# A change to a kernel

A Trainium2 kernel in raw Bass. Each change is traced through the code before it is run; then its result is given, and at the end why.

## The inputs

From the reference program:

~~~python
D_MODEL = 1024
BATCH = 1
SEQ = 256
DEPTH = 2
N_MIXERS = 2
MIX_WIDTH = D_MODEL
MEM_TOKENS = 256
MEM_HEADS = 4
MEM_WIDTH = MIX_WIDTH // 4
MEM_HEAD_DIM = MEM_WIDTH // MEM_HEADS
MAIN_WIDTH = MIX_WIDTH - MEM_WIDTH
ML_HEADS = 4
ML_HEAD_DIM = MAIN_WIDTH // ML_HEADS
ML_CHUNK = 64
CONV_WIDTH = 4
MLA_HEADS = 6
MLA_NOPE = 128
MLA_ROPE = 64
MLA_QK = MLA_NOPE + MLA_ROPE
MLA_V = MAIN_WIDTH // MLA_HEADS
Q_LORA = 384
KV_LORA = 128
ROPE_THETA = 10000.0
Q_BLOCK = 128
D_FF = 3584
N_EXPERTS = 8
TOP_K = 2
EPS = 1e-6
ML_IN = 4 * MAIN_WIDTH + 2 * ML_HEADS + MEM_WIDTH
MLA_IN = Q_LORA + KV_LORA + MLA_ROPE + MEM_WIDTH
kernel_name = "hybrid_mlstm_mla_memory_moe"
_drawn_inputs = setup_inputs
def setup_inputs(seed: int = 0) -> dict:
    key = jax.random.key(seed)
    ks = iter(jax.random.split(key, 48))
    f32 = jnp.float32
    nrm = lambda shape, fan_in: jax.random.normal(next(ks), shape, f32) * fan_in ** -0.5
    gain = lambda n: 1.0 + 0.02 * jax.random.normal(next(ks), (n,), f32)
    x = jax.random.normal(next(ks), (BATCH, SEQ, D_MODEL), f32)
    mem = jax.random.normal(next(ks), (BATCH, MEM_TOKENS, D_MODEL), f32)
    offset = jax.random.randint(next(ks), (BATCH, 1), 0, 1024, dtype=jnp.int32)
    positions = offset + jnp.arange(SEQ, dtype=jnp.int32)[None, :]
    return {
        "x": x, "mem": mem, "positions": positions,
        "mem_norm": gain(D_MODEL), "w_mem_kv": nrm((D_MODEL, 2 * MEM_WIDTH), D_MODEL),
        "ln_mix0": gain(D_MODEL), "w_in0": nrm((D_MODEL, ML_IN), D_MODEL),
        "conv_w0": nrm((CONV_WIDTH, 2 * MAIN_WIDTH), CONV_WIDTH),
        "b_i0": 0.1 * jax.random.normal(next(ks), (ML_HEADS,), f32),
        "b_f0": 3.0 + 0.1 * jax.random.normal(next(ks), (ML_HEADS,), f32),
        "h_norm0": gain(ML_HEAD_DIM), "mq_norm0": gain(MEM_HEAD_DIM), "mk_norm0": gain(MEM_HEAD_DIM),
        "w_out0": nrm((MIX_WIDTH, D_MODEL), MIX_WIDTH),
        "ln_ffn0": gain(D_MODEL), "w_gate0": nrm((D_MODEL, D_FF), D_MODEL),
        "w_up0": nrm((D_MODEL, D_FF), D_MODEL), "w_down0": nrm((D_FF, D_MODEL), D_FF),
        "ln_mix1": gain(D_MODEL), "w_in1": nrm((D_MODEL, MLA_IN), D_MODEL),
        "cq_norm1": gain(Q_LORA), "ckv_norm1": gain(KV_LORA),
        "w_uq1": nrm((Q_LORA, MLA_HEADS * MLA_QK), Q_LORA),
        "w_ukv1": nrm((KV_LORA, MLA_HEADS * (MLA_NOPE + MLA_V)), KV_LORA),
        "q_norm1": gain(MLA_QK), "k_norm1": gain(MLA_QK),
        "mq_norm1": gain(MEM_HEAD_DIM), "mk_norm1": gain(MEM_HEAD_DIM),
        "w_out1": nrm((MIX_WIDTH, D_MODEL), MIX_WIDTH),
        "ln_ffn1": gain(D_MODEL), "w_router1": nrm((D_MODEL, N_EXPERTS), D_MODEL),
        "we_gate1": nrm((N_EXPERTS, D_MODEL, D_FF), D_MODEL),
        "we_up1": nrm((N_EXPERTS, D_MODEL, D_FF), D_MODEL),
        "we_down1": nrm((N_EXPERTS, D_FF, D_MODEL), D_FF),
    }
def setup_inputs(seed=0):
    import zlib
    import numpy as np
    out = dict(_drawn_inputs(seed))
    spreads = {}
    factors = {'mem_norm': 3.296,
     'b_i0': 64.0,
     'mq_norm0': 8.0,
     'mk_norm0': 4.388,
     'ln_mix1': 3.004,
     'cq_norm1': 4.691,
     'ckv_norm1': 3.122,
     'q_norm1': 2.763,
     'k_norm1': 4.873,
     'mq_norm1': 8.0,
     'mk_norm1': 8.0,
     'ln_ffn1': 4.959}
    for name, (base, spread) in spreads.items():
        noise = np.random.default_rng([zlib.crc32(name.encode()), seed]).standard_normal(out[name].shape)
        drawn = base * np.exp(spread * noise) if base else spread * noise
        out[name] = __import__('jax').numpy.asarray(drawn.astype(out[name].dtype))
    for name, factor in factors.items():
        out[name] = (out[name] * factor).astype(out[name].dtype)
    return out
~~~

## The kernel

This version passes the check below. Parts that the changes do not touch are left out, as marked.

~~~python
from contextlib import ExitStack
import concourse.bass as bass
from concourse import mybir
F32 = mybir.dt.float32
F32R = mybir.dt.float32r
I32 = mybir.dt.int32
ALU = mybir.AluOpType
ACT = mybir.ActivationFunctionType
AX = mybir.AxisListType.X
P = 128
EPS = 1e-6
ROPE_THETA = 10000.0
# ... lines 13 to 32 left out
):
    _, S, D = x.shape
    TB = S // P
    KD = D // P
# ... lines 37 to 44 left out
    TAPS = conv_w0.shape[0]
# ... lines 46 to 60 left out
    with ExitStack() as ctx:
        sem_of = {}
        def sem(name):
            if name not in sem_of:
                sem_of[name] = ctx.enter_context(nc.semaphore(name))
            return sem_of[name]
        def sb(name, shape, dt=F32, scope=ctx):
            return scope.enter_context(nc.sbuf_tensor(name, shape, dt))
        B = [ctx.enter_context(nc.psum_tensor(f"bank{i}", [P, 512], F32)) for i in range(8)]
# ... lines 70 to 73 left out
        xT_hi = sb("xT_hi", [P, KD, S], F32R)
        xT_lo = sb("xT_lo", [P, KD, S], F32R)
        xr = sb("xr", [P, TB, D])
        ident = sb("ident", [P, P])
        ones = sb("ones", [P, P])
        upto = sb("upto", [P, 2, P])
        before = sb("before", [P, P])
        negmask = sb("negmask", [P, 3, P])
        iota = sb("iota", [P, P])
        earlier = sb("earlier", [P, NE, NE])
        gain_rows = sb("gain_rows", [P, P])
        gains = sb("gains", [P, P])
        conv_rows = sb("conv_rows", [TAPS * QKB, P])
# ... lines 87 to 89 left out
        w_router = sb("w_router", [P, KD, NE])
# ... lines 91 to 110 left out
        convw = sb("convw", [P, TAPS * QKB])
# ... lines 112 to 114 left out
        with part:
# ... lines 116 to 125 left out
            qk_in = sb("qk_in", [P, 2, QB, S + TAPS - 1], scope=part)
# ... lines 127 to 171 left out
        wr_wide = hnorm_bc[:, 0:2 * KD * NE]
# ... lines 173 to 185 left out
        def k_halves(w, c0, n):
            v = w.rearrange("(j k p) n -> j p k n", j=2, p=P)
            return [add_chunk((KD // 2, n), v[j, :, :, c0:c0 + n]) for j in range(2)]
        C_MEM = k_halves(w_mem_kv, 0, 2 * MEMW)[0]
        C_GM = k_halves(w_in0, 4 * MAIN, 2 * LH + MEMW)[0]
        C_QK = len(chunks)
        for t in range(8):
            k_halves(w_in0, t * 384, 384)
        C_V = C_QK + 8
        C_OUT0 = len(chunks)
# ... lines 196 to 216 left out
        UP, DOWN = (KD // 2, FC), (2, D)
# ... lines 218 to 223 left out
        def raw_piece(c, shape, half):
            k0, nk = pieces_of(shape)[half]
            return view(raw, c % RAW_SLOTS, shape)[:, k0:k0 + nk, :]
# ... lines 227 to 231 left out
        xT = (xT_hi, xT_lo)
# ... lines 233 to 238 left out
        N_EARLY = 2 * KD
# ... lines 240 to 244 left out
        three_banks = lambda t, tb: B[(6, 4, 0, 6, 4, 6)[t - TILE_UKV] + tb]
        q2 = [scr[:, 0:4, :].rearrange("p a b -> p (a b)")[:, i * H12 * ROPE:(i + 1) * H12 * ROPE].rearrange(
            "p (t h a d) -> p t h a d", t=TB, h=AH, a=2) for i in range(2)]
        last_pair = scr[:, 4:6, :].rearrange("p a b -> p (a b)")
        q_squares = [None, (last_pair[:, 0:384], last_pair[:, 384:768]),
                     (c1[:, 1, 0:384], flat3(c2[:, :, :])[:, 0:384])]
        k_squares = kT[:, :, :].rearrange("p h s -> p (h s)")
        mq_squares = qT[:, :, :].rearrange("p h s -> p (h s)")[:, 0:TB * MEMW]
        k_r = c2[:, :, 0:ROPE]
        tile_bank = lambda t, tb: B[4 + 2 * (t % 2) + tb]
        def copied(t):
            return t + 1 if t <= TILE_OUT0 else t
        def shape_of(c):
            return sizes.get(c, UP)
        block = ctx.enter_context(nc.Block())
        @block.sync
        def _(sp):
            for t in range(TB):
                sp.dma_start(mem_rows[t], mem.rearrange("o (b p) d -> p (o b) d", p=P)[:, t, :]).then_inc(
                    sem(f"mem_here{t}"), 16)
            shape0, src0 = sizes[C_MEM], straight[C_MEM]
            for half, there in enumerate((sem("first_half_here"), raw_here[0])):
                k0, nk = pieces_of(shape0)[half]
                sp.dma_start(raw_piece(C_MEM, shape0, half), src0[:, k0:k0 + nk, :]).then_inc(there, 16)
# ... lines 269 to 301 left out
                def step(c, f, last=None, more=more):
                    for w in (gate, up):
                        for j in range(2):
                            fetch(c, UP, w(j, f), more)
                            c += 1
                    if last is not None:
                        for j in range(2):
                            fetch(c, DOWN, down(j, last), more)
                            c += 1
# ... lines 311 to 366 left out
        def _(pool):
            n = 0
            def step(ins):
                nonlocal n
                n += 1
                ins.then_inc(sem("pool_step"), 1)
# ... lines 373 to 379 left out
            fill(ident[:, :], 0.0, [[-1, P]], 0, 1, ALU.not_equal, 1.0)
# ... lines 381 to 396 left out
            step(pool.memset(qk_in[:, :, :, 0:TAPS - 1], 0.0))
# ... lines 398 to 448 left out
        def _(pe):
            def mm(o, a, b, start, stop, **kw):
                return pe.matmul(o, a, b, start=start, stop=stop, skip_group_check=True, **kw)
            def transpose_rows(src, nk, bank0=0, normed=None, after=None):
                for t in range(TB):
                    if after is not None:
                        pe.wait_ge(sem(after[0]), after[1] + t + 1)
                    if normed is not None:
                        pe.wait_ge(sem("rows_normed"), normed + t + 1)
                    for k in range(0, nk, 2):
                        for kk in (k, k + 1):
                            last = pe.transpose(B[bank0 + k // 2][:, (kk - k) * S + t * P:(kk - k) * S + (t + 1) * P],
                                                src(t, kk), ident[:, :])
                        if t == TB - 1:
                            last.then_inc(sem("xT_psum"), 1)
            def keep_busy(n, bank):
                for _ in range(n):
                    pe.transpose(B[bank][:, 0:P], ident[:, :], ident[:, :])
            tiles = [0]
            def columns(parts, n, bank, ready=None, between=None, rows_first=False, turn_order=(1, 2, 3, 4), inside=None,
# ... lines 469 to 475 left out
                for j, (c, shape, ks) in enumerate(parts):
                    if j == 1 and between:
                        between()
                    if rows_first and j == len(parts) - 1:
                        pe.wait_ge(lo_ready, 2 * c + 2)
                        for tb in range(TB):
                            for half, (k0, nk) in enumerate(pieces_of(shape)):
                                w = [split_piece(x, c, shape, half) for x in wS]
                                for i, k in enumerate(ks[k0:k0 + nk]):
# ... lines 485 to 489 left out
                                elif half == 1:
                                    last.then_inc(sem("first_rows"), 1)
                        continue
                    for half, (k0, nk) in enumerate(pieces_of(shape)):
                        if ready is not None:
                            pe.wait_ge(sem("xT_ready"), ready + turn_order[ks[k0] // 2])
                        pe.wait_ge(lo_ready, 2 * c + half + 1)
                        w = [split_piece(x, c, shape, half) for x in wS]
                        for i, k in enumerate(ks[k0:k0 + nk]):
# ... lines 499 to 531 left out
            def full(c, n):
                return [(c, (KD // 2, n), range(0, 4)), (c + 1, (KD // 2, n), range(4, 8))]
            pe.wait_ge(sem("ident_ready"), 1)
            keep_busy(12, 6)
            for t in range(TB):
                pe.wait_ge(sem(f"mem_here{t}"), 16)
                for k in range(KD):
                    last = pe.transpose(B[k // 2][:, (k % 2) * S + t * P:(k % 2) * S + (t + 1) * P],
                                        mem_rows[t][:, k * P:(k + 1) * P], ident[:, :])
                    if t == TB - 1 and k % 2:
                        last.then_inc(sem("xT_psum"), 1)
                if t == 0:
                    pe.wait_ge(sem("early_rows_here"), 16 * len(EARLY))
                    pe.transpose(B[4][:, 0:N_EARLY], gain_rows[0:N_EARLY, :], ident[0:N_EARLY, 0:N_EARLY]).then_inc(
                        sem("gains_psum"), 1)
            keep_busy(28, 5)
            def x_turned():
                pe.wait_ge(sem("gains_ready"), 1)
                transpose_rows(lambda t, k: xr[:, t, k * P:(k + 1) * P], KD, bank0=4, normed=0)
# ... lines 551 to 554 left out
            def rest_turned():
                pe.wait_ge(sem("rows_here"), 16 * N_ROW_DMAS)
                pe.transpose(B[2][:, 0:P], gain_rows[:, :], ident[:, :])
                pe.transpose(B[3][:, 0:TAPS * QKB], conv_rows[:, :], ident[0:TAPS * QKB, 0:TAPS * QKB]).then_inc(
                    sem("gains_psum"), 1)
            def gates_turned():
                pe.wait_ge(sem("tile_evacuated"), 1)
                for g in range(2):
                    for t in range(TB):
                        last = pe.transpose(B[6][0:LH, g * S + t * P:g * S + (t + 1) * P],
                                            gm[:, t, g * LH:(g + 1) * LH], ident[:, :])
                last.then_inc(sem("gates_psum"), 1)
                for pair in range(2):
                    for t in range(TB):
                        last = pe.transpose(B[7][:, pair * S + t * P:pair * S + (t + 1) * P],
                                            gm[:, t, 2 * LH + pair * P:2 * LH + (pair + 1) * P], ident[:, :])
                last.then_inc(sem("qmT_psum"), 1)
            def keys_turned():
                pe.wait_ge(sem("km_normed"), 1)
                for pair in range(2):
                    for t in range(TB):
                        last = pe.transpose(B[4][:, pair * S + t * P:pair * S + (t + 1) * P],
                                            km[:, t, pair * P:(pair + 1) * P], ident[:, :])
                last.then_inc(sem("kmT_psum"), 1)
            def peaks():
                pe.wait_ge(sem("gate_rows_ready"), 1)
                for g, row in enumerate((3, 5)):
                    for t in range(TB):
                        last = pe.transpose(B[5][:, (g * TB + t) * LH:(g * TB + t + 1) * LH],
                                            gr[:, row, t * P:(t + 1) * P], ident[0:LH, 0:LH])
# ... lines 585 to 589 left out
            for t in range(4):
# ... lines 591 to 594 left out
                for j in range(2):
                    c = C_QK + 2 * t + j
                    for half in range(2):
                        pe.wait_ge(lo_ready, 2 * c + half + 1)
                        w = [split_piece(x, c, (4, 384), half) for x in wS]
                        for q in range(QB):
                            dst = B[2 * (t % 2) + q // 2][:, (q % 2) * S:(q % 2 + 1) * S]
                            for i in range(2):
                                k = 4 * j + 2 * half + i
                                for a, b in TERMS:
                                    last = mm(dst, w[a][:, i, q * P:(q + 1) * P], xT[b][:, k, :],
                                              start=(k == 0 and q % 2 == 0 and (a, b) == (0, 0)),
                                              stop=(k == KD - 1 and (a, b) == TERMS[-1]))
# ... lines 608 to 625 left out
            def mem_turned(layer):
                for hd in range(MH):
                    pe.wait_ge(sem("mem_probs"), MH * layer + hd + 1)
                    for t in range(TB):
                        for mb in range(2):
                            last = pe.transpose(B[hd][:, (t * 2 + mb) * P:(t * 2 + mb + 1) * P],
                                                pm(t, hd)[:, mb * P:(mb + 1) * P], ident[:, :])
# ... lines 633 to 663 left out
                    mm(bank[:, S:S + LD + 1], decay[:, hd, P:S], vA[:, 0, hd, 0:LD + 1], True, False)
                    mm(bank[:, S:S + LD + 1], decay[:, hd, S:S + P], vA[:, 1, hd, 0:LD + 1], False, True).then_inc(
                        sem("mnum_psum"), 1)
            pe.wait_ge(sem("decay_exp"), LH)
            proj(full(C_V, 384), 384, between=lambda: mem_scores(0, kmTs_0))
            pe.wait_ge(sem("kmT_ready"), 1)
            proj(full(C_V + 2, 384), 384, between=lambda: mem_turned(0))
# ... lines 671 to 677 stand in the diff
                    last = pe.transpose(B[2 * t + k // 4][:, (k % 4) * P:(k % 4 + 1) * P], h[:, t, k * P:(k + 1) * P], ident[:, :])
                    if k % 4 == 3:
                        last.then_inc(sem("xT_psum"), 1)
            proj(full(C_OUT0, 512), 512, ready=8)
            proj(full(C_OUT0 + 2, 512), 512, ready=8, rows_first=True, inside=lambda: block_turned(0))
            def ffn_piece(c, j, which, tb):
                w = [split_piece(x, c + j // 2, UP, j % 2) for x in wS]
                for i in range(2):
                    k = 2 * j + i
                    for a, b in TERMS:
                        last = mm(B[2 * which + tb][:, :], xT[a][:, k, tb * P:(tb + 1) * P], w[b][:, i, :],
                                  start=(k == 0 and (a, b) == (0, 0)), stop=(k == KD - 1 and (a, b) == TERMS[-1]))
# ... lines 690 to 698 left out
            def act_turned(n):
                pe.wait_ge(sem("act_done"), n + 1)
                for q in range(FB):
                    for tb in range(TB):
                        last = pe.transpose(B[2 + q // 2][:, (q % 2) * S + tb * P:(q % 2) * S + (tb + 1) * P],
                                            act_f[:, tb * FC + q * P:tb * FC + (q + 1) * P], ident[:, :])
# ... lines 705 to 712 left out
                    for t in range(TB):
                        for half in range(2):
                            for a, b in TERMS:
                                last = mm(B[4 + 2 * t + half][:, :], aT[a][:, j, t * P:(t + 1) * P],
                                          w[b][:, 0, half * 512:(half + 1) * 512],
                                          start=(start and j == 0 and (a, b) == (0, 0)), stop=False)
                    last.then_inc(piece_used, 1)
# ... lines 720 to 726 stand in the diff
                        last.then_inc(piece_used, 1)
                    elif j == 1:
                        block_turned(1)
            ffn_in(C_FFN + 2, 1, 0)
            def ffn_step(i, n, start, middle=None):
                c, more = C_FFN + 4, 6 * i
                pe.wait_ge(sem("silu_done"), n + 1)
# ... lines 734 to 737 left out
            def last_turned():
                pe.wait_ge(sem("silu_done"), NF)
                pe.wait_ge(sem("act_done"), NF)
                for tb in range(TB):
                    for q in range(FB):
                        last = pe.transpose(B[tb][:, q * P:(q + 1) * P], act_f[:, tb * FC + q * P:tb * FC + (q + 1) * P],
                                            ident[:, :])
# ... lines 745 to 763 left out
            transpose_rows(lambda t, k: h[:, t, k * P:(k + 1) * P], KD, after=("rows_added", TB))
# ... lines 765 to 774 left out
            for pair in range(2):
                for t in range(TB):
                    last = pe.transpose(B[2][:, pair * S + t * P:pair * S + (t + 1) * P],
                                        c2[:, t, ROPE + pair * P:ROPE + (pair + 1) * P], ident[:, :])
# ... lines 779 to 782 left out
            def heads_turned(src, b, dst):
                for hd in (2 * b, 2 * b + 1):
                    for t in range(TB):
                        last = pe.transpose(dst[:, (hd % 2) * S + t * P:(hd % 2) * S + (t + 1) * P],
                                            src[:, t, hd, 0:NOPE], ident[:, :])
                last.then_inc(sem("headsT_psum"), 1)
            def pair_turned(src, j, dst):
                for t in range(TB):
                    last = pe.transpose(dst[:, t * P:(t + 1) * P],
                                        src[:, t, 2 * j:2 * j + 2, :].rearrange("p h d -> p (h d)"), ident[:, :])
# ... lines 793 to 818 left out
            def probs_turned(hd):
                pe.wait_ge(sem("probs_ready"), hd + 1)
                for i in range(3):
                    last = pe.transpose(B[4 + hd % 4][:, i * P:(i + 1) * P], scr[:, hd, i * P:(i + 1) * P], ident[:, :])
                last.then_inc(sem("pT_psum"), 1)
            def values(hd):
# ... lines 825 to 829 left out
                if hd % 2:
                    last.then_inc(sem("xT_psum"), 1)
            def mem_rows_turned():
                for kk in range(2):
                    for t in range(TB):
                        last = pe.transpose(B[3][:, kk * S + t * P:kk * S + (t + 1) * P],
                                            y[:, t, MAIN + kk * P:MAIN + (kk + 1) * P], ident[:, :])
                last.then_inc(sem("xT_psum"), 1)
# ... lines 838 to 871 left out
            for t in range(TB):
                pe.wait_ge(sem("rows_added"), 2 * TB + t + 1)
                for k in range(KD):
                    last = pe.transpose(B[2 * t + k // 4][:, (k % 4) * P:(k % 4 + 1) * P], h[:, t, k * P:(k + 1) * P], ident[:, :])
                    if k % 4 == 3:
                        last.then_inc(sem("router_psum"), 1)
            for t in range(TB):
                pe.wait_ge(sem("router_first"), t + 1)
                pe.wait_ge(sem("router_second"), t + 1)
                for k in range(KD):
                    last = mm(B[4 + t][:, 0:KD * NE], hT[t][:, k * P:(k + 1) * P], wr_wide[:, k * NE:(k + KD) * NE], k == 0, k == KD - 1)
# ... lines 883 to 891 left out
            def gather(u, rows):
                pe.wait_ge(sem("onehot_ready"), u + 1)
                for k in range(KD):
# ... lines 895 to 909 left out
            def turn_rows():
                for t in range(TB):
                    last = pe.transpose(B[3][:, t * P:(t + 1) * P], F(onehot[:, t, :]), ident[:, :])
                last.then_inc(sem("rows_turned"), 1)
            def gathered_turned(u):
                pe.wait_ge(sem("rows_gathered"), 16 * u)
                for k in range(KD):
                    last = pe.transpose(B[k // 4][:, (k % 4) * P:(k % 4 + 1) * P], xg[:, k * P:(k + 1) * P], ident[:, :])
                    if k % 4 == 3:
                        last.then_inc(sem("gather_psum"), 1)
            def e_in(c, which, more, gathered=None):
                for j in range(4):
# ... lines 922 to 925 left out
                    for i in range(2):
                        k = 2 * j + i
                        for a, b in TERMS:
                            last = mm(B[which][:, :], xT[a][:, k, 0:P], w[b][:, i, :],
                                      start=(k == 0 and (a, b) == (0, 0)), stop=(k == KD - 1 and (a, b) == TERMS[-1]))
                    last.then_inc(piece_used, 1)
            def e_turn(n):
                pe.wait_ge(sem("eact_done"), n + 1)
                for q in range(FB):
                    last = pe.transpose(B[2][:, q * P:(q + 1) * P], act_f[:, q * P:(q + 1) * P], ident[:, :])
                last.then_inc(sem("eaT_psum"), 1)
            def e_turn_halves(n):
                pe.wait_ge(sem("eact_done"), n + 1)
                for q in range(FB):
                    last = pe.transpose(B[(2, 6)[q // 2]][:, (q % 2) * P:(q % 2 + 1) * P], act_f[:, q * P:(q + 1) * P],
                                        ident[:, :])
# ... lines 942 to 1037 left out
        def _(act):
            steps = [0]
            def step(ins):
                steps[0] += 1
                ins.then_inc(sem("act_step"), 1)
            def settle():
                act.wait_ge(sem("act_step"), steps[0])
            done = [0]
            def split_high(p, shape, more=0, lap=0):
# ... lines 1047 to 1049 left out
                elif half == 0 or p == 2 * C_MEM + 1:
# ... lines 1051 to 1053 left out
                act.activation(split_piece(w_hi, c, shape, half), raw_piece(c, shape, half), ACT.Copy).then_inc(hi_ready, 1)
            def splits_to(p):
                while done[0] <= p:
                    split_high(done[0], shape_of(done[0] // 2))
                    done[0] += 1
# ... lines 1059 to 1072 left out
            def high_T(nk, base, gain, bank0=0, after=None, k0=0):
                for b in range(nk // 2):
                    act.wait_ge(sem("xT_psum"), base + b + 1)
                    if after is not None:
                        act.wait_ge(piece_used, after + b + 1)
                    for kk in range(2):
                        k = 2 * b + kk
                        ins = act.activation(xT_hi[:, k0 + k, :], B[bank0 + b][:, kk * S:(kk + 1) * S], ACT.Copy,
                                             scale=1.0 if gain is None else gains[:, gain + k:gain + k + 1])
                    ins.then_inc(sem("xT_hi_ready"), 1)
# ... lines 1083 to 1085 left out
            for name in EARLY:
                a, vec = rows[name]
                act.dma_start(gain_rows[a:a + KD, :], vec.rearrange("(k p) -> k p", p=P)).then_inc(
# ... lines 1089 to 1096 left out
            act.activation(gains[:, 0:N_EARLY], B[4][:, 0:N_EARLY], ACT.Copy).then_inc(sem("gains_ready"), 1)
# ... lines 1098 to 1100 left out
            high_T(4, 2, G["mem"] + 4, bank0=2, k0=4)
# ... lines 1102 to 1107 left out
            high_T(KD, 4, G["mix0"], bank0=4, after=0)
# ... lines 1109 to 1111 left out
            for t in range(TB):
                act.activation(vm[:, t, :], B[t][:, MEMW:2 * MEMW], ACT.Copy, scale=stat[:, 4, t:t + 1]).then_inc(
# ... lines 1114 to 1116 left out
            for tb in range(TB):
                ins = act.activation(gm[:, tb, :], tile_bank(0, tb)[:, 0:264], ACT.Copy)
            ins.then_inc(sem("tile_evacuated"), 1)
            def qk_out(t):
# ... lines 1121 to 1123 left out
                for b in range(2):
                    n = min(2, QB - 2 * b)
                    act.activation(qk_in[:, t % 2, 2 * b:2 * b + n, TAPS - 1:],
                                   B[2 * (t % 2) + b][:, 0:n * S].rearrange("p (q s) -> p q s", q=n), ACT.Copy)
                for q in range(QB):
                    b = QB * t + q
                    w = (TAPS - 1) * QKB + b
                    ins = act.activation(qkT[:, b, :], B[2 * (t % 2) + q // 2][:, (q % 2) * S:(q % 2 + 1) * S], ACT.Copy,
# ... lines 1132 to 1135 left out
            act.activation(gains[:, N_EARLY:P], B[2][:, N_EARLY:P], ACT.Copy).then_inc(sem("gains_ready"), 1)
            act.activation(convw[:, :], B[3][:, 0:TAPS * QKB], ACT.Copy).then_inc(sem("gains_ready"), 1)
# ... lines 1138 to 1140 left out
            settle()
# ... lines 1142 to 1149 left out
            act.activation(kmT[:, :, :].rearrange("p a s -> p (a s)"), B[4][:, :], ACT.Copy).then_inc(sem("kmT_ready"), 1)
# ... lines 1151 to 1156 left out
            splits_to(2 * C_V + 3)
            qk_out(3)
            splits_to(2 * C_V + 7)
# ... lines 1160 to 1168 left out
            def mem_turned(layer, pmT):
                for hd in range(MH):
                    act.wait_ge(sem("mem_pT_psum"), MH * layer + hd + 1)
                    act.activation(pmT(hd), by_block(B[hd][:, :]), ACT.Copy).then_inc(sem("mem_pT"), 1)
            def values_out(t):
                whole(C_V + 2 * t + 2)
                for tb in range(TB):
                    ins = act.activation(vA[:, tb, 2 * t:2 * t + 2, 0:LD],
                                         tile_bank(1 + t, tb)[:, 0:384].rearrange("p (h d) -> p h d", h=2), ACT.Copy)
                ins.then_inc(sem("tile_evacuated"), 1)
            def gates_out(t):
                if t == 0:
                    whole(C_V + 6)
                for tb in range(TB):
                    if t == 1 and tb == 0:
                        act.wait_ge(sem("first_rows"), 1)
                    if t == 1 and tb == 1:
                        whole(C_V + 8)
# ... lines 1187 to 1190 left out
            splits_to(2 * C_V + 9)
            mem_turned(0, pmT_0)
            splits_to(2 * C_V + 11)
# ... lines 1194 to 1197 left out
            splits_to(2 * C_V + 15)
            act.wait_ge(sem("mem_out_psum"), 1)
            splits_to(2 * C_OUT0)
# ... lines 1201 to 1208 left out
            splits_to(2 * C_OUT0 + 3)
            gates_out(1)
            high_T(KD, 8, None)
            splits_to(2 * C_OUT0 + 7)
# ... lines 1213 to 1219 left out
            act.wait_ge(sem("tile_evacuated"), copied(TILE_OUT0))
            for t in range(TB):
                half_sumsq(t, 0)
            for t in range(TB):
                act.wait_ge(sem("rows_added"), t + 1)
                half_sumsq(t, 1)
                for b in range(2):
                    act.wait_ge(sem("xT_psum"), 12 + 2 * t + b + 1)
                    for kk in range(4):
# ... lines 1229 to 1234 stand in the diff
                act.wait_ge(piece_used, 2 * (c + more))
                if not isinstance(n, int) or n > 0:
                    act.wait_ge(sem("act_done"), n)
                for tb in range(TB):
                    ins = act.activation(silu_g[:, tb * FC:(tb + 1) * FC], B[tb][:, :], ACT.Silu,
                                         scale=stat[:, 4, 36 + tb:37 + tb])
                ins.then_inc(sem("silu_done"), 1)
            def high_act(n):
                for b in range(2):
                    act.wait_ge(sem("aT_psum"), 2 * n + b + 1)
                    ins = act.activation(aT_hi[:, 2 * b:2 * b + 2, :].rearrange("p q s -> p (q s)"), B[2 + b][:, :], ACT.Copy)
# ... lines 1246 to 1267 left out
            for tb in range(TB):
                act.wait_ge(sem("aT_psum"), 2 * (NF - 1) + tb + 1)
                act.activation(xT_hi[:, 0:FB, tb * P:(tb + 1) * P], B[tb][:, :].rearrange("p (q s) -> p q s", q=FB),
                               ACT.Copy).then_inc(sem("aT_hi_last"), 1)
# ... lines 1272 to 1274 left out
            high_T(KD, 16, G["mix1"])
# ... lines 1276 to 1278 left out
            for tb in range(TB):
                ins = act.activation(c1[:, tb, :], tile_bank(TILE_IN1, tb)[:, :], ACT.Copy,
# ... lines 1281 to 1292 left out
            for tb in range(TB):
                ins = act.activation(c2[:, tb, :], tile_bank(TILE_IN1 + 1, tb)[:, 0:320], ACT.Copy,
# ... lines 1295 to 1299 left out
            def ukv_out(i):
                whole(C_UKV + i + 1)
                for part_i, dst in ((0, kS), (1, vS)):
                    for tb in range(TB):
                        src = three_banks(TILE_UKV + i, tb)[:, :].rearrange("p (h d) -> p h d", h=2)
                        ins = act.activation(dst[:, tb, 2 * i:2 * i + 2, :], src[:, :, part_i * NOPE:(part_i + 1) * NOPE],
                                             ACT.Copy, scale=stat[:, 4, L0 + 2 + tb:L0 + 3 + tb])
                    ins.then_inc(sem("keys_copied" if part_i == 0 else "tile_evacuated"), 1)
            def uq_out(i):
                whole(C_UQ + i + 1)
                for tb in range(TB):
                    ins = act.activation(qS[:, tb, 2 * i:2 * i + 2, :].rearrange("p h d -> p (h d)"),
                                         three_banks(TILE_UQ + i, tb)[:, 0:384], ACT.Copy,
# ... lines 1313 to 1325 left out
            def turned(dst, src, n, **kw):
                act.wait_ge(sem("headsT_psum"), n)
                act.activation(dst, src, ACT.Copy, **kw).then_inc(sem("headsT_ready"), 1)
# ... lines 1329 to 1336 left out
            act.activation(qmT[:, :, :].rearrange("p a s -> p (a s)"), B[2][:, :], ACT.Copy).then_inc(sem("qmT_copied"), 1)
# ... lines 1338 to 1358 left out
            def probs_turned(hd):
                act.wait_ge(sem("pT_psum"), hd + 1)
                act.activation(pT[:, hd, :], B[4 + hd % 4][:, 0:384], ACT.Copy).then_inc(sem("pT_ready"), 1)
# ... lines 1362 to 1381 left out
            high_T(2, 22, None, bank0=3, k0=6)
# ... lines 1383 to 1385 left out
            high_T(2, 23, None, bank0=2)
            probs_exp(5)
            probs_turned(4)
            high_T(2, 24, None, bank0=3, k0=2)
# ... lines 1390 to 1392 left out
            high_T(2, 25, None, bank0=0, k0=4)
# ... lines 1394 to 1397 left out
            for t in range(TB):
                act.wait_ge(sem("router_psum"), 2 * t + 1)
                act.activation((act_f, silu_g)[t][:, 0:512], B[2 * t][:, :], ACT.Copy).then_inc(sem("router_first"), 1)
# ... lines 1401 to 1404 left out
            for t in range(TB):
                act.activation(xr[:, t, :], h[:, t, :], ACT.Copy).then_inc(sem("rows_kept"), 1)
            def gathered(u):
                for b in range(2):
                    act.wait_ge(sem("gather_psum"), 2 * u + b + 1)
                    for kk in range(4):
                        k = 4 * b + kk
                        ins = act.activation(xT_hi[:, k, 0:P], B[b][:, kk * P:(kk + 1) * P], ACT.Copy,
# ... lines 1413 to 1419 left out
            def e_high(n):
                act.wait_ge(sem("eaT_psum"), n + 1)
                act.activation(aT_hi[:, :, 0:P], B[2][:, :].rearrange("p (q s) -> p q s", q=FB), ACT.Copy).then_inc(
                    sem("eaT_hi"), 1)
            def keep_gate(u):
                act.wait_ge(sem("slots_known"), u + 1)
                act.activation(gslot[:, :], slot[:, 0:2], ACT.Copy).then_inc(sem("turned"), 1)
            def unit(u, last=False):
# ... lines 1428 to 1447 left out
                for b in range(2):
                    act.wait_ge(sem("eaT_half_psum"), 2 * u + b + 1)
                    act.activation(aT_hi[:, 2 * b:2 * b + 2, 0:P], B[(2, 6)[b]][:, 0:2 * P].rearrange("p (q s) -> p q s", q=2),
                                   ACT.Copy).then_inc(sem("eaT_half_hi"), 1)
# ... lines 1452 to 1457 left out
                if last:
                    act.wait_ge(sem("rows_turned"), u - (NE - 1) + 1)
                    act.activation(onehotT[:, :], B[3][:, 0:S], ACT.Copy).then_inc(sem("onehotT_ready"), 1)
# ... lines 1461 to 1465 left out
                for half in range(2):
                    if last and half:
                        act.wait_ge(piece_used, 2 * (C_MOE + FFN_CHUNKS + more))
                    act.activation((ys_hi if last else y_out)[:, half * 512:(half + 1) * 512], B[4 + half][:, :], ACT.Copy,
# ... lines 1470 to 1492 left out
        def _(dve):
            steps = [0]
            def step(ins):
                steps[0] += 1
                ins.then_inc(sem("dve_step"), 1)
            def settle():
                dve.wait_ge(sem("dve_step"), steps[0])
            def chain(ins):
                step(ins)
                settle()
# ... lines 1503 to 1508 left out
            def splits_to(p):
                while done[0] <= p:
                    split_low(done[0], shape_of(done[0] // 2))
                    done[0] += 1
# ... lines 1513 to 1535 left out
            def low_T(nk, base, gain, bank0=0, k0=0):
                for b in range(nk // 2):
                    dve.wait_ge(sem("xT_hi_ready"), base + b + 1)
                    for kk in range(2):
                        k = 2 * b + kk
                        ins = dve.scalar_tensor_tensor(
                            out=xT_lo[:, k0 + k, :], in0=B[bank0 + b][:, kk * S:(kk + 1) * S],
                            scalar=1.0 if gain is None else gains[:, gain + k:gain + k + 1],
                            in1=F(xT_hi[:, k0 + k, :]), op0=ALU.mult, op1=ALU.subtract)
                    ins.then_inc(sem("xT_ready"), 1)
            dve.wait_ge(sem("gains_ready"), 1)
            low_T(4, 0, G["mem"])
            splits_to(2 * C_MEM + 1)
            low_T(4, 2, G["mem"] + 4, bank0=2, k0=4)
# ... lines 1550 to 1557 left out
            low_T(KD, 4, G["mix0"], bank0=4)
# ... lines 1559 to 1589 left out
                              ALU.mult).then_inc(sem("km_normed"), 1)
            splits_to(2 * C_QK + 7)
            dve.wait_ge(sem("gate_ln"), 1)
            settle()
            chain(dve.tensor_tensor(gr[:, 2, :], gr[:, 2, :], gr[:, 1, :], ALU.subtract))
            dve.wait_ge(sem("consts_ready"), 1)
            chain(dve.memset(gr[:, 7, :], 1.0))
            chain(dve.tensor_tensor_scan(gr[:, 6, :], gr[:, 7, :], gr[:, 2, :], 0.0, ALU.mult, ALU.add))
# ... lines 1598 to 1604 stand in the diff
                        settle()
                    for q in range(QB):
                        b = QB * t + q
                        ins = dve.scalar_tensor_tensor(
                            out=qkT[:, b, :], in0=qk_in[:, t % 2, q, tap:tap + S],
                            scalar=convw[:, tap * QKB + b:tap * QKB + b + 1], in1=qkT[:, b, :],
                            op0=ALU.mult, op1=ALU.add)
                        if tap == 0 and q == QB - 1:
# ... lines 1613 to 1618 stand in the diff
            splits_to(2 * C_QK + 11)
            dve.wait_ge(sem("gate_cols_psum"), 1)
            chain(dve.tensor_copy(small[:, 0:2 * TB * LH], B[5][:, 0:2 * TB * LH]))
            conv(1)
            splits_to(2 * C_QK + 13)
            dve.wait_ge(sem("peak_psum"), 1)
            for hd in range(LH):
                peak = B[6 + hd // 2][:, (hd % 2) * S:(hd % 2 + 1) * S]
                step(dve.tensor_scalar(decay[:, hd, 0:S], peak, small[:, hd:hd + 1], 0.0, ALU.subtract, ALU.max))
# ... lines 1628 to 1634 stand in the diff
            dve.tensor_scalar(kmTs_0, kmT[:, :, :], small[:, 40:41], float(MD) ** -0.5, ALU.mult, ALU.mult).then_inc(
                sem("mem_ops_ready"), 1)
            for hd in range(LH):
# ... lines 1638 to 1644 stand in the diff
                    step(dve.tensor_reduce(msmall[:, 3, hd:hd + MH + 1:MH],
                                           B[hd][:, :].rearrange("p (t s) -> p t s", t=TB), AX, ALU.max))
                settle()
                dve.scalar_tensor_tensor(out=msmall[:, 1, :], in0=msmall[:, 3, :], scalar=-1.0, in1=msmall[:, 0, :],
                                         op0=ALU.mult, op1=ALU.mult).then_inc(sem("mem_bias"), 1)
            def mem_out(layer):
                dve.wait_ge(sem("mem_probs"), MH * (layer + 1))
                chain(dve.reciprocal(msmall[:, 3, :], msmall[:, 2, :]))
                dve.wait_ge(sem("mem_out_psum"), layer + 1)
                dve.tensor_tensor(
                    y[:, :, MAIN:].rearrange("p t (h d) -> p t h d", h=MH),
# ... lines 1656 to 1662 stand in the diff
            splits_to(2 * C_V + 13)
            for hd in range(LH):
                dve.wait_ge(sem("mscores_psum"), hd + 1)
                if hd == 0:
                    settle()
# ... lines 1668 to 1674 stand in the diff
                dve.wait_ge(sem("head_sumsq"), hd + 1)
                den = B[hd][:, LD:LD + S + 1:S]
                step(dve.tensor_scalar(small[:, 24 + hd:24 + hd + LH + 1:LH], den, -1.0, None, ALU.mult))
                settle()
                step(dve.tensor_tensor(rec[:, :, hd], small[:, 24 + hd:24 + hd + LH + 1:LH], den, ALU.max))
            settle()
            chain(dve.tensor_tensor(small[:, 16:24], small[:, 16:24], small[:, 8:16], ALU.max))
            chain(dve.reciprocal(small[:, 16:24], small[:, 16:24]))
# ... lines 1683 to 1692 left out
                                                  op1=ALU.mult))
            settle()
            def gated(half, t):
                if t:
                    dve.wait_ge(sem("tile_evacuated"), 4 + half)
                else:
                    dve.wait_ge(sem("gate_first"), half + 1)
# ... lines 1700 to 1712 stand in the diff
            for t in range(TB):
                step(dve.tensor_scalar(angle[:, 0, t, :], angle[:, 0, t, :], small[:, t:t + 1], None, ALU.mult))
            settle()
            for i, shift in ((2, 0.0), (3, 0.25)):
                chain(dve.tensor_scalar(angle[:, 1], angle[:, 0], INV_2PI, shift, ALU.mult, ALU.add))
                chain(dve.tensor_scalar(angle[:, 1], angle[:, 1], MAGIC, None, ALU.add))
                chain(dve.tensor_scalar(angle[:, 1], angle[:, 1], MAGIC, None, ALU.subtract))
# ... lines 1720 to 1727 left out
            for copy in range(2):
                ins = dve.tensor_tensor(wr_wide[:, copy * KD * NE:(copy + 1) * KD * NE].rearrange("p (k e) -> p k e", k=KD), w_router[:, :, :],
                                        gains[:, G["ffn1"]:G["ffn1"] + KD].unsqueeze(2).to_broadcast([P, KD, NE]), ALU.mult)
# ... lines 1731 to 1752 left out
            add_tile(TILE_OUT0, C_OUT0, 0)
            splits_to(2 * C_FFN + 3)
            def second_half_added(tb):
                if tb == 0:
                    first_rows[0] += 1
                    dve.wait_ge(sem("first_rows"), first_rows[0])
                else:
                    dve.wait_ge(piece_used, 2 * (C_OUT0 + 4))
# ... lines 1761 to 1773 stand in the diff
            second_half_added(1)
            low_block(0, 1)
            low_block(1, 0)
            low_block(1, 1)
            sums[0] += 2 * TB
            dve.wait_ge(sem("sumsq_ready"), sums[0])
            chain(dve.tensor_reduce(stat[:, 3, 36:36 + TB], stat[:, 0, 0:2 * TB].rearrange("p (t a) -> p t a", t=TB), AX,
# ... lines 1781 to 1818 left out
            for tb in range(TB):
                dve.wait_ge(sem("aT_hi_last"), tb + 1)
                dve.tensor_tensor(xT_lo[:, 0:FB, tb * P:(tb + 1) * P], B[tb][:, :].rearrange("p (q s) -> p q s", q=FB),
                                  F(xT_hi[:, 0:FB, tb * P:(tb + 1) * P]), ALU.subtract).then_inc(sem("aT_last"), 1)
# ... lines 1823 to 1834 left out
            low_T(KD, 16, G["mix1"])
# ... lines 1836 to 1849 left out
            low_T(4, 20, G["cq"])
# ... lines 1851 to 1870 left out
            def queries_rotated(heads, halves):
# ... lines 1872 to 1876 left out
                settle()
# ... lines 1878 to 1890 left out
            settle()
# ... lines 1892 to 1910 left out
            mem_max(1)
            for i in range(3):
                query_sums(i)
            settle()
# ... lines 1915 to 1947 left out
            low_T(2, 22, None, bank0=3, k0=6)
# ... lines 1949 to 1951 left out
            low_T(2, 23, None, bank0=2)
            probs_scaled(5)
            low_T(2, 24, None, bank0=3, k0=2)
            splits_to(2 * C_OUT1 + 3)
            splits_to(2 * C_OUT1 + 4)
            low_T(2, 25, None, bank0=0, k0=4)
# ... lines 1958 to 1964 left out
            def route(t):
# ... lines 1966 to 1972 left out
                settle()
# ... lines 1974 to 1980 left out
            settle()
# ... lines 1982 to 2002 left out
            def gate_weights():
# ... lines 2004 to 2009 left out
                settle()
# ... lines 2011 to 2013 left out
                settle()
                for n, src in enumerate((posc[:, 0:TB, :], rt[:, 5], rt[:, 12])):
                    step(dve.tensor_copy(tab[:, 0:NE, n, :].rearrange("p e t -> p t e"), src))
                settle()
# ... lines 2018 to 2027 left out
            def extra_units():
# ... lines 2029 to 2038 left out
                settle()
                for n in range(3):
                    step(dve.tensor_reduce(tab[:, NE:NE + NU_MAX, n, :], extra[:, n], AX, ALU.add))
                settle()
# ... lines 2043 to 2045 left out
            def gathered(u):
                for b in range(2):
                    dve.wait_ge(sem("gather_hi"), 2 * u + b + 1)
                    for kk in range(4):
                        k = 4 * b + kk
                        ins = dve.scalar_tensor_tensor(
                            out=xT_lo[:, k, 0:P], in0=B[b][:, kk * P:(kk + 1) * P],
                            scalar=gains[:, G["ffn1"] + k:G["ffn1"] + k + 1], in1=F(xT_hi[:, k, 0:P]),
# ... lines 2054 to 2178 left out
~~~

## The check

Each version is built for the chip and then run in the instruction-level simulator with its race detector on. The run must end, and the outputs must be finite and agree with the reference within bounds. A version can fail by a data race, a semaphore race, a deadlock, NaN or inf, wrong values, a read of memory that it has not written, or a refusal by the build. The simulator fills memory that was never written with NaN and refuses most reads of bytes that still belong to an earlier tile. The race detector takes semaphore waits and drains, with what follows from them, as order. Queue order serves between TensorE's matmuls and transposes, except in the row-tile case below; on another engine it does not order a compute instruction's write after an earlier compute instruction's read, whatever the distance. It also counts as data races, when nothing orders them, two engines on one PSUM bank and 32-partition quadrant, reads included; two matmuls from different row tiles of one tiling mode into one bank and quadrant; and two Pool instructions in which different Q7 cores both read or both write the same 16 partitions, the cores being counted from each operand's start partition. A wait on an engine's compute instruction covers its earlier compute instructions. Most reads of SBUF or PSUM bytes last written under another tensor's name are refused, padding included.

## Change 1, to the kernel above

~~~diff
--- before.py
+++ after.py
@@ -671,7 +671,22 @@
             mem_sums(0, pmT_0, B[0])
             proj(full(C_V + 4, 384), 384, between=head_scores, late=head_sums)
             proj(full(C_V + 6, 384), 384, rows_first=True)
-            transpose_rows(lambda t, k: y[:, t, k * P:(k + 1) * P], KD, after=("y_ready", 0))
+            def y_turned(t, k):
+                return pe.transpose(B[k // 2][:, (k % 2) * S + t * P:(k % 2) * S + (t + 1) * P],
+                                    y[:, t, k * P:(k + 1) * P], ident[:, :])
+            pe.wait_ge(sem("y_gated"), 2)
+            for k in range(KD):
+                y_turned(0, k)
+            pe.wait_ge(sem("y_gated"), 3)
+            y_turned(1, 0)
+            y_turned(1, 1).then_inc(sem("xT_psum"), 1)
+            y_turned(1, 2)
+            y_turned(1, 6)
+            pe.wait_ge(sem("y_gated"), 4)
+            y_turned(1, 3).then_inc(sem("xT_psum"), 1)
+            y_turned(1, 4)
+            y_turned(1, 5).then_inc(sem("xT_psum"), 1)
+            y_turned(1, 7).then_inc(sem("xT_psum"), 1)
             def block_turned(t):
                 pe.wait_ge(sem("rows_added"), t + 1)
                 for k in range(KD):
@@ -720,7 +735,9 @@
             pe.wait_ge(lo_ready, 2 * C_FFN + 4)
             for tb in range(TB):
                 for j in range(4):
-                    if j % 2 == 0:
+                    if (tb, j) == (0, 0):
+                        pe.wait_ge(sem("xT_lo_pair"), 1)
+                    elif j % 2 == 0 or (tb, j) == (0, 1):
                         pe.wait_ge(sem("xT_ready"), 12 + 2 * tb + j // 2 + 1)
                     last = ffn_piece(C_FFN, j, 0, tb)
                     if tb == TB - 1:
@@ -1229,6 +1246,8 @@
                         k = 4 * b + kk
                         ins = act.activation(xT_hi[:, k, t * P:(t + 1) * P], B[2 * t + b][:, kk * P:(kk + 1) * P], ACT.Copy,
                                              scale=gains[:, G["ffn0"] + k:G["ffn0"] + k + 1])
+                        if (t, k) == (0, 1):
+                            ins.then_inc(sem("xT_hi_pair"), 1)
                     ins.then_inc(sem("xT_hi_ready"), 1)
             rows_added[0] = TB
             def silu_gate(c, more, n):
@@ -1598,7 +1617,7 @@
             chain(dve.tensor_tensor(gr[:, 3, :], gr[:, 0, :], gr[:, 6, :], ALU.subtract))
             chain(dve.tensor_tensor_scan(gr[:, 4, :], gr[:, 7, :], gr[:, 3, :], 0.0, ALU.mult, ALU.max))
             dve.tensor_tensor(gr[:, 5, :], gr[:, 6, :], gr[:, 4, :], ALU.add).then_inc(sem("gate_m"), 1)
-            def conv(t):
+            def conv(t, behind_tap=()):
                 dve.wait_ge(sem("qk_copied"), t + 1)
                 for tap in range(TAPS - 2, -1, -1):
                     if tap < TAPS - 2:
@@ -1613,6 +1632,8 @@
                             ins.then_inc(sem("conv_done"), 1)
                         else:
                             step(ins)
+                    if tap and behind_tap:
+                        behind_tap[TAPS - 2 - tap]()
             splits_to(2 * C_QK + 9)
             dve.wait_ge(sem("gains_ready"), 3)
             conv(0)
@@ -1628,7 +1649,7 @@
                 dve.tensor_scalar(decay[:, hd, S:S + P], peak[:, P:S], small[:, LH + hd:LH + hd + 1], 0.0, ALU.subtract,
                                   ALU.max).then_inc(sem("decay_exp"), 1)
             splits_to(2 * C_QK + 15)
-            conv(2)
+            conv(2, (lambda: splits_to(2 * C_V), lambda: splits_to(2 * C_V + 1)))
             splits_to(2 * C_V + 3)
             chain(dve.tensor_tensor(small[:, 40:41], gains[:, G_MQ[0]:G_MQ[0] + 1], gains[:, G_MK[0]:G_MK[0] + 1], ALU.mult))
             dve.wait_ge(sem("kmT_ready"), 1)
@@ -1638,7 +1659,6 @@
                 dve.wait_ge(sem("decay_ready"), hd + 1)
                 diag = decay[:, hd, :].rearrange("p (b c) -> p b c", b=3)[:, 0:3:2, :]
                 step(dve.tensor_tensor(diag, diag, upto[:, :, :], ALU.mult))
-            conv(3)
             def mem_max(layer):
                 for hd in range(MH):
                     dve.wait_ge(sem("mem_scores"), MH * layer + hd + 1)
@@ -1656,7 +1676,10 @@
                     B[layer][:, :].rearrange("p (t h d) -> p t h d", t=TB, h=MH),
                     msmall[:, 3, :].rearrange("p (t h) -> p t h", t=TB).unsqueeze(3).to_broadcast([P, TB, MH, MD]),
                     ALU.mult).then_inc(sem("mem_added"), 1)
-            mem_max(0)
+            def memory_behind_tap():
+                splits_to(2 * C_V + 4)
+                mem_max(0)
+            conv(3, (memory_behind_tap, lambda: splits_to(2 * C_V + 5)))
             splits_to(2 * C_V + 9)
             splits_to(2 * C_V + 11)
             mem_out(0)
@@ -1668,7 +1691,7 @@
                 dve.scalar_tensor_tensor(out=decay[:, hd, :], in0=B[hd][:, 0:384], scalar=float(LD) ** -0.5,
                                          in1=decay[:, hd, :], op0=ALU.mult, op1=ALU.mult).then_inc(
                     sem("mweights_ready"), 1)
-            splits_to(2 * C_V + 15)
+            splits_to(2 * C_OUT0)
             ogv = og[:, :, :].rearrange("p t (h d) -> p t h d", h=LH)
             rec = small[:, 16:24].rearrange("p (t h) -> p t h", t=TB)
             for hd in range(LH):
@@ -1700,13 +1723,11 @@
                 cols = slice(384 * half, 384 * half + 384)
                 return dve.tensor_tensor(y[:, t, cols], y[:, t, cols], og[:, t, cols], ALU.mult)
             for t in range(TB):
-                step(gated(0, t))
-            splits_to(2 * C_OUT0)
-            settle()
-            for t in range(TB):
-                gated(1, t).then_inc(sem("y_ready"), 1)
+                gated(0, t).then_inc(sem("y_gated"), 1)
+                gated(1, t).then_inc(sem("y_gated"), 1)
+            low_T(2, 8, None)
             splits_to(2 * C_OUT0 + 1)
-            low_T(KD, 8, None)
+            low_T(6, 9, None, bank0=1, k0=2)
             splits_to(2 * C_OUT0 + 7)
             dve.wait_ge(sem("tables_here"), 16 * 4)
             chain(dve.tensor_copy(small[:, 0:TB], pos_i[:, :]))
@@ -1761,13 +1782,20 @@
                 dve.tensor_tensor(h[:, tb, 512:1024], tile_bank(TILE_OUT0 + 1, tb)[:, :], h[:, tb, 512:1024],
                                   ALU.add).then_inc(sem("rows_added"), 1)
             def low_block(t, b):
-                dve.wait_ge(sem("xT_hi_ready"), 12 + 2 * t + b + 1)
+                if (t, b) != (0, 0):
+                    dve.wait_ge(sem("xT_hi_ready"), 12 + 2 * t + b + 1)
                 for kk in range(4):
                     k = 4 * b + kk
+                    if (t, k) == (0, 0):
+                        dve.wait_ge(sem("xT_hi_pair"), 1)
+                    if (t, k) == (0, 2):
+                        dve.wait_ge(sem("xT_hi_ready"), 13)
                     ins = dve.scalar_tensor_tensor(
                         out=xT_lo[:, k, t * P:(t + 1) * P], in0=B[2 * t + b][:, kk * P:(kk + 1) * P],
                         scalar=gains[:, G["ffn0"] + k:G["ffn0"] + k + 1], in1=F(xT_hi[:, k, t * P:(t + 1) * P]),
                         op0=ALU.mult, op1=ALU.subtract)
+                    if (t, k) == (0, 1):
+                        ins.then_inc(sem("xT_lo_pair"), 1)
                 ins.then_inc(sem("xT_ready"), 1)
             second_half_added(0)
             low_block(0, 0)
~~~

### Trace

1. Inventory, in diff order.
 - PE: `transpose_rows(... y ...)` becomes `y_turned`, banks B[0..3], waits `y_gated` 2, 3, 4, four `xT_psum` increments.
 - PE first FFN gate tile: (0,0) waits `xT_lo_pair` 1; (0,1) waits `xT_ready` 13.
 - ACT block turn: `xT_hi_pair` is raised after (t,k)=(0,1).
 - DVE `conv` gets callbacks; conv(2) and conv(3) carry splits and `mem_max(0)`.
 - DVE split up to `2 * C_OUT0` moves ahead of the head loop.
 - DVE gating: order (0,0),(1,0),(0,1),(1,1) as (half,t), all on `y_gated`; `low_T` is cut into 2 and 6 columns.
 - DVE `low_block(0,0)`: waits `xT_hi_pair`, then `xT_hi_ready` 13 before k=2; raises `xT_lo_pair` after k=1.

2. Do the gated columns cover the turned ones? The loop runs t outside, half inside, so `y_gated` 2 means y[:,0,0:768] is gated. Value 3 adds y[:,1,0:384], which is k=0..2, and value 4 adds k=3..5. Columns k=6,7 come from `mem_out(0)`, an earlier DVE instruction, and a wait on an engine's compute instruction covers its earlier compute instructions. After value 3 the PE turns k=0,1,2,6 only. Each source is ready.

3. `xT_psum` stands at 8 after mem and x. The new increments follow (1,1), (1,3), (1,5), (1,7), making 9, 10, 11, 12, with B[0], B[1], B[2], B[3] complete at each. ACT `high_T(KD, 8, None)` waits for 9 to 12 in that bank order. Could k=6, turned early, share a bank with a reader? It goes to B[3], which ACT reads only after 12.

4. Split `low_T`: `low_T(2, 8, None)` waits `xT_hi_ready` 9 and reads B[0]. `low_T(6, 9, None, bank0=1, k0=2)` waits 10, 11, 12, reads B[1], B[2], B[3] and writes k=2..7. `xT_ready` reaches 9, then 12, and `proj(full(C_OUT0, 512), 512, ready=8)` asks for 9 first. The split `2 * C_OUT0` its first piece needs was issued before the head loop. The counts agree.

5. Does the new gate order block? gated(1,0) waits `gate_first` 2 and gated(0,1) waits `tile_evacuated` 4. ACT's `gates_out(1)` follows `first_rows` 1, which needs `lo_ready` up to piece 2*C_V+15; DVE passed that before the head loop. ACT lines 1187 to 1190 are left out, but no printed line of that path needs `y_gated`. The y values being gated are settled by the `settle()` above `gated`. The dropped `step` leaves `steps[0]` consistent, since neither side counts it.

6. conv callbacks: TAPS=4, taps run 2, 1, 0. After tap 2 the index is 0, after tap 1 it is 1, and tap 0 calls none. Each following tap begins with `settle()`, so the qkT accumulation stays ordered. Does `mem_max(0)` inside conv(3) close a cycle? It needs `mem_scores`, issued by PE between chunks C_V and C_V+1. Those need `lo_ready` through half 1 of C_V and `mem_ops_ready`, both issued before conv(3). The extra splits 2*C_V+4 and +5 need high pieces that ACT makes under `splits_to(2 * C_V + 7)`. The body of `split_low` is left out; nothing printed shows a cycle.

7. The FFN block turn. `block_turned(0)` writes B[2*t + k//4], so t=0, k=0..3 all lie in B[0], 128 columns each, on all partitions. ACT runs
 `ins = act.activation(xT_hi[:, k, t * P:(t + 1) * P], B[2 * t + b][:, kk * P:(kk + 1) * P]`
 for k=0, 1, raises `xT_hi_pair`, then reads B[0][:,256:384] and B[0][:,384:512] for k=2, 3. It raises `xT_hi_ready` to 13 only after k=3.

8. Question: what orders DVE's k=0 read after ACT's k=2 and k=3 reads of B[0]? DVE waits only `xT_hi_pair` 1 there; the 13 wait has moved to k=2. DVE then reads `B[2 * t + b][:, kk * P:(kk + 1) * P]`, columns 0:128 of B[0], while ACT reads columns 256:512 of it. The earlier wait for 13 kept all four ACT reads ahead of DVE's. The Trainium skill's PSUM page says ScalarE-read against VectorE-read on one bank and quadrant collides even at disjoint columns. No printed wait runs from DVE's first read back to ACT k=2, nor does ACT wait for DVE between k=1 and k=2. The accesses are unordered.

9. Question: where does the early PE tile write? `ffn_piece(C_FFN, j, 0, tb)` targets `B[2 * which + tb]`; with which=0 and tb=0 this is B[0], all 512 columns, with `start` true at k=0. PE now passes on `xT_lo_pair` 1, raised by DVE after k=1. At that moment ACT may still be reading k=2, 3 from B[0], and DVE has yet to read columns 256:512 for k=2, 3. `xT_ready` 13, which marked the end of those reads, is awaited only at (0,1), after piece (0,0) has issued. Does `lo_ready` 2*C_FFN+4 help? DVE issues `splits_to(2 * C_FFN + 3)` before the low blocks, so it does not. The matmul can overwrite turned h values that DVE still needs: a race on bytes as well as on the bank.

10. Remaining counts: (0,2) waits 14, (1,0) waits 15, (1,2) waits 16, and the low blocks supply them in order (0,0), (0,1), (1,0), (1,1). `low_block(0,0)` asks for 13 only from k=2; the others keep their own wait. No count is off, so no hang arises here.

11. Weighing. Steps 2 to 6 close on printed waits. Steps 8 and 9 give unordered accesses to B[0]: ACT against DVE, then PE's write against both. The detector judges by ordering, so timing does not save them. Wrong values could follow from PE's overwrite, but the race comes first. The forecast is a data race in the FFN block turn of the first layer.

Verdict before the run: it fails with a data race (chance of passing: 3 in 100).

### Result

The version failed with a data race.

~~~text
PsumBankConflict: PSUM bank conflict (core 0): DVE READ(bank0) and the earlier Activation READ(bank0) both use PSUM bank 0, partitions 0-31, and nothing orders them: the earlier instruction is Activation instruction #159 and engine DVE is only synchronized with Activation instructions through #157.
Prior Instruction I-5343 : ACT Activation out=[dt.float32r@xT_hi_set+768:[[2048, 128], [1, 128]]] in=[dt.float32@bank0_set+384:[[512, 128], [1, 128]], 0, dt.float32@gains_set+19:[[128, 128], [1, 1]], 0] func=ActivationFunctionType.Copy  update:S[xT_hi_ready]++1
Current Instruction I-7246 : DVE TensorScalarPtr wait:S[xT_hi_pair]>=1 out=[dt.float32r@xT_lo_set:[[2048, 128], [1, 128]]] in=[dt.float32@bank0_set:[[512, 128], [1, 128]], dt.float32@gains_set+16:[[128, 128], [1, 1]], dt.float32@xT_hi_set:[[2048, 128], [1, 128]]] op0=AluOpType.mult reverse0=False op1=AluOpType.subtract reverse1=False apply_transpose=False is_tensor_scalar_addr=False is_scalar_tensor_tensor=True is_tensor_tensor_scan=False negate_second_output=False 
~~~

## Trying a fix

Step 8 found this: DVE I-7246, released by `xT_hi_pair`, reads `bank0` columns 0:128 unordered against I-5343, ACT's k=3 read at offset 384. Step 9 adds PE's write to the same bank. DVE must await `xT_hi_ready` 13 and PE `xT_ready` 13, leaving no use for the pair semaphores.

~~~diff
--- before.py
+++ after.py
@@ -736,7 +736,5 @@
             for tb in range(TB):
                 for j in range(4):
-                    if (tb, j) == (0, 0):
-                        pe.wait_ge(sem("xT_lo_pair"), 1)
-                    elif j % 2 == 0 or (tb, j) == (0, 1):
+                    if j % 2 == 0:
                         pe.wait_ge(sem("xT_ready"), 12 + 2 * tb + j // 2 + 1)
                     last = ffn_piece(C_FFN, j, 0, tb)
@@ -1247,6 +1245,4 @@
                         ins = act.activation(xT_hi[:, k, t * P:(t + 1) * P], B[2 * t + b][:, kk * P:(kk + 1) * P], ACT.Copy,
                                              scale=gains[:, G["ffn0"] + k:G["ffn0"] + k + 1])
-                        if (t, k) == (0, 1):
-                            ins.then_inc(sem("xT_hi_pair"), 1)
                     ins.then_inc(sem("xT_hi_ready"), 1)
             rows_added[0] = TB
@@ -1783,18 +1779,11 @@
                                   ALU.add).then_inc(sem("rows_added"), 1)
             def low_block(t, b):
-                if (t, b) != (0, 0):
-                    dve.wait_ge(sem("xT_hi_ready"), 12 + 2 * t + b + 1)
+                dve.wait_ge(sem("xT_hi_ready"), 12 + 2 * t + b + 1)
                 for kk in range(4):
                     k = 4 * b + kk
-                    if (t, k) == (0, 0):
-                        dve.wait_ge(sem("xT_hi_pair"), 1)
-                    if (t, k) == (0, 2):
-                        dve.wait_ge(sem("xT_hi_ready"), 13)
                     ins = dve.scalar_tensor_tensor(
                         out=xT_lo[:, k, t * P:(t + 1) * P], in0=B[2 * t + b][:, kk * P:(kk + 1) * P],
                         scalar=gains[:, G["ffn0"] + k:G["ffn0"] + k + 1], in1=F(xT_hi[:, k, t * P:(t + 1) * P]),
                         op0=ALU.mult, op1=ALU.subtract)
-                    if (t, k) == (0, 1):
-                        ins.then_inc(sem("xT_lo_pair"), 1)
                 ins.then_inc(sem("xT_ready"), 1)
             second_half_added(0)
~~~

Waiting for `xT_hi_ready` 13 puts all four ACT reads of `B[0]` before DVE's first; `xT_ready` 13 puts DVE's last read before PE's write. The counts 13 to 16 stay as they were. The split callbacks, the early `y` turns and the cut `low_T` remain; the failing run reached the FFN block with them in place. The remaining risk is a left-out line that depends on their new order, which weighs little. Chance of passing: 91 in 100.

The patched version passed the check.

The run confirms that waits for 13, before DVE's first low part and before PE's first gate tile, remove the reported conflict and pass the check; the version was not run on a chip. The patch cures the fault by giving up the pair handoff. "leaving no use for the pair semaphores" holds only with k=0..3 of t=0 together in B[0]; turning k=2, 3 into another free bank could keep it.

## Why change 1 failed

The deciding rule is on the PSUM page of the Trainium skill: two engines on one bank and quadrant need an order, reads included. Before the change, DVE waited for `xT_hi_ready` 13 ahead of k=0, and PE for `xT_ready` 13 ahead of its first gate tile.

A chip is exposed as well: the page measured ScalarE-read with VectorE-read on one bank and quadrant giving `PSUM_COLLISION` and mostly wrong data when they overlap.

The trace in hindsight. The forecast was right, for the right cause, which step 8 names.

Step 9's second fault was not reported, since the run stopped earlier; it is likely real from the code. The patched version lacks it, because PE again waits for `xT_ready` 13 before it writes B[0].

Steps 5 and 6 rested partly on left-out lines (ACT's gate code, the body of `split_low`). The patched version keeps those parts of the change, so its pass settles their doubts for the simulator.

To carry over. When a semaphore is raised partway through a group of PSUM reads so that another engine may start earlier, check every access that it releases, a matmul's write included, against the reads that remain: each must be in another bank or another 32-partition quadrant, or be ordered against those reads by another wait (for a write over bytes still to be read, after them).
